# Hybrid stack of LRU, chunked RWKV recurrence and gated convolutional FFNs

A Trainium2 kernel in Tile, and a series of changes to it. Each change is traced through the code, then its result is given.

The kernel runs an LRU layer, an FFN, an RWKV layer and a second FFN over 512 tokens of width 1024. Large products split each fp32 operand into a high and a low F32R part and accumulate in PSUM banks of the tag `bank`. Side work is written as Python generators queued on lanes; `background` adds a rate to `self.due` and advances a lane's generator by one yield for each whole unit, so the rates fix the order in which instructions are traced. In the RWKV part, `prepare` turns `AR` and `BK` into scaled operands, `solve` inverts triangular blocks built from them, and `step` walks the chunks with a running state. Tile derives waits and slot releases from the traced order, so a read sees exactly the writes traced before it.

## The inputs

The reference program's inputs, by name, type and shape:

~~~text
x: float32 [1, 512, 1024]
lru_norm: float32 [1, 1024]
lru_w_in: float32 [1, 1024, 2048]
lru_b_in: float32 [1, 2048]
lru_conv_w: float32 [1, 4, 1024]
lru_conv_b: float32 [1, 1024]
lru_gate_w: float32 [1, 2, 16, 64, 64]
lru_gate_b: float32 [1, 2, 16, 64]
lru_lambda: float32 [1, 1024]
lru_w_out: float32 [1, 1024, 1024]
lru_b_out: float32 [1, 1024]
rwkv_norm: float32 [1, 1024]
rwkv_mix: float32 [1, 6, 1024]
rwkv_w_rkv: float32 [1, 3, 1024, 1024]
rwkv_w0: float32 [1, 1024]
rwkv_w1: float32 [1, 1024, 64]
rwkv_w2: float32 [1, 64, 1024]
rwkv_a0: float32 [1, 1024]
rwkv_a1: float32 [1, 1024, 64]
rwkv_a2: float32 [1, 64, 1024]
rwkv_g1: float32 [1, 1024, 160]
rwkv_g2: float32 [1, 160, 1024]
rwkv_k_k: float32 [1, 1024]
rwkv_k_a: float32 [1, 1024]
rwkv_r_k: float32 [1, 16, 64]
rwkv_ln_w: float32 [1, 1024]
rwkv_ln_b: float32 [1, 1024]
rwkv_w_out: float32 [1, 1024, 1024]
ffn_norm: float32 [2, 1024]
ffn_w_up: float32 [2, 1024, 6144]
ffn_conv_w: float32 [2, 3, 3072]
ffn_conv_b: float32 [2, 3072]
ffn_w_down: float32 [2, 3072, 1024]
final_norm: float32 [1024]
~~~

## The kernel

This version passes the check below. Parts that the changes do not touch are left out, as marked.

~~~python
from contextlib import ExitStack
import concourse.bass as bass
import concourse.tile as tile
from concourse import mybir
from concourse.masks import make_identity
F32 = mybir.dt.float32
F32R = mybir.dt.float32r
AF = mybir.ActivationFunctionType
ALU = mybir.AluOpType
AX = mybir.AxisListType
PSUM = bass.MemoryType.PSUM
DRAM = bass.MemoryType.DRAM
P = 128
D = 1024
T = 512
KB = D // P
DFF = 3072
FB = DFF // P
C = 64
NC = T // C
EPS = 1e-6
GN_EPS = 64e-5
DECAY_C = 0.6065306597126334
N4 = 21
PARAMS = [
    [("lru_b_in", 16), ("lru_conv_w", 32), ("lru_conv_b", 8),
     ("lru_gate_b", 16), ("lru_lambda", 8), ("lru_b_out", 8),
     ("rwkv_norm", 8), ("rwkv_w0", 8), ("rwkv_a0", 8), ("rwkv_k_k", 8)],
    [("rwkv_mix", 48), ("rwkv_k_a", 8), ("rwkv_r_k", 8), ("rwkv_ln_w", 8),
     ("rwkv_ln_b", 8), ("ffn_norm", 16)],
    [("ffn_conv_w0", 72), ("ffn_conv_b0", 24)],
    [("ffn_conv_w1", 72), ("ffn_conv_b1", 24)],
]
class Kernel:
    def __init__(self, ctx, tc, I, out, upto=None):
        self.ctx, self.tc, self.nc, self.I, self.out, self.upto = ctx, tc, tc.nc, I, out, upto
    def mm3(self, ps, w, x, start, stop):
        nc = self.nc
        wh, wl = w
# ... lines 40 to 42 left out
        nc.tensor.matmul(ps, wl, xh, start=False, stop=stop)
    def push(self, task, lane=0):
        self.tasks[lane].append(task)
    def background(self, n, lane=0):
        tasks = self.tasks[lane]
        self.due[lane] += n
        while self.due[lane] >= 1:
            self.due[lane] -= 1
            while tasks and next(tasks[0], None) is None:
                tasks.pop(0)
    def drain(self):
        for lane, tasks in enumerate(self.tasks):
            while tasks:
                self.background(1, lane)
    def bank(self, name="ps"):
        return self.psum.tile([P, 512], F32, tag="bank", name=name, bufs=8)
    def b4(self, dt, shape, name):
        return self.xsp.tile([P] + list(shape), dt, tag="b4", name=name, bufs=N4)
    def pair(self, name):
        t = self.b4(F32R, (2, T), name)
        return t[:, 0], t[:, 1]
    def split(self, src, hi, lo, dve=False):
        (self.nc.vector.tensor_copy if dve else self.nc.scalar.copy)(hi, src)
        self.nc.vector.tensor_tensor(lo, src, hi.bitcast(F32), ALU.subtract)
    def plan_weights(self):
        I = self.I
        plan = []
        def add(w, r0, c0, k=2):
            plan.append((w[r0 : r0 + k * P, c0 : c0 + D // k].rearrange("(k p) c -> p k c", p=P), k))
        def full(w, groups, rows=8):
            for g in groups:
                for k in range(0, rows, 2):
                    add(w, k * P, g * 512)
        def ffn(l):
            up, dn = I["ffn_w_up"][l], I["ffn_w_down"][l]
            def gu(third):
                for sub in range(2):
                    for half in range(2):
                        for k in range(0, 8, 2):
                            add(up, k * P, half * DFF + third * 1024 + sub * 512)
            def dd(third):
                for g in range(2):
                    for k in range(0, 8, 2):
                        add(dn, third * 1024 + k * P, g * 512)
            gu(0)
            gu(1)
            dd(0)
            gu(2)
            dd(1)
            dd(2)
        full(I["lru_w_in"][0], [2, 3, 0, 1])
        full(I["lru_w_out"][0], [0, 1])
        ffn(0)
        for i in (1, 0):
            full(I["rwkv_w_rkv"][0, i], [0, 1])
        for g in range(4):
            for k in range(0, 8, 4):
                add(I["rwkv_w_rkv"][0, 2], k * P, g * 256, 4)
        for h in range(2):
            for g in range(4):
                add(I["rwkv_w_out"][0], h * 512, g * 256, 4)
        ffn(1)
        self.plan = plan
        self.loaded, self.splitted = {}, {}
        self.n_load = self.n_split = self.n_used = 0
    def weights_load(self, upto):
        while self.n_load < min(upto, len(self.plan)):
            i = self.n_load
# ... lines 111 to 114 left out
            self.n_load += 1
    def weights_split(self, upto):
        while self.n_split < min(upto, len(self.plan)):
            i = self.n_split
# ... lines 119 to 132 left out
    def project_gen(self, xs, evac, nob=4, kb=8, kc=2, join=2):
        pss = [self.bank(f"acc{o}") for o in range(nob)]
        n = kb // kc
        for cs in [[c] for c in range(n - join)] + [list(range(max(n - join, 0), n))]:
            ws = [self.next_weights() for _ in cs]
            for o in range(nob):
                for c, (wh, wl) in zip(cs, ws):
                    for k in range(kc):
                        kk = c * kc + k
                        self.mm3(pss[o], (wh[:, k, o * P : (o + 1) * P], wl[:, k, o * P : (o + 1) * P]),
                                 xs[kk], kk == 0, kk == kb - 1)
                        if k % 2:
                            if kk == kb - 1:
                                evac(o, pss[o])
                            last = o == nob - 1 and k == kc - 1 and c == cs[-1]
                            half = len(cs) == 2 and 2 * o + 2 == nob and k == kc - 1 and c == cs[-1]
                            yield c + 1 if last else c if half else 0
    def project(self, *args, after=None, rate=2, rate1=0, **kw):
        for c in self.project_gen(*args, **kw):
            self.background(rate)
            self.background(rate1, 1)
            if c and after:
                after(c - 1)
    def setup(self):
        self.tasks, self.due = ([], []), [0, 0]
        nc, tc, ctx = self.nc, self.tc, self.ctx
        self.const = ctx.enter_context(tc.tile_pool(name="const", bufs=1))
        self.psum = ctx.enter_context(tc.tile_pool(name="psum", bufs=1, space=PSUM))
        self.xsp = ctx.enter_context(tc.tile_pool(name="xsp", bufs=1))
        dram = ctx.enter_context(tc.tile_pool(name="dram", bufs=1, space=DRAM))
        self.xd = dram.tile([P, KB, T], F32, name="xd")
        self.tgd = dram.tile([160, T], F32, name="tgd")
        c = self.const
        self.x = c.tile([P, KB, T], F32, name="x")
        self.ident = c.tile([P, P], F32, name="ident")
        make_identity(nc, self.ident)
        self.inv_d = c.tile([P, 1], F32, name="inv_d")
        nc.vector.memset(self.inv_d, 1.0 / D)
        half = lambda i: slice(i * 64, i * 64 + 64)
        self.masks = ms = [c.tile([P, 2, C], F32, name=f"mask{q}") for q in range(2)]
        for q in range(2):
            nc.gpsimd.memset(ms[q], 1.0)
            for e in range(2):
                for z in range(2):
                    m = ms[q][half(e), z, :]
                    nc.gpsimd.affine_select(m, m, [[1, C]], ALU.is_gt if z != q else ALU.is_ge, 0.0, base=0, channel_multiplier=-1)
        self.mhalf = c.tile([P, 1], F32, name="mhalf")
        nc.vector.memset(self.mhalf, -0.5)
        self.pv = c.tile([P, 4 * P], F32, name="pv")
        self.col = {}
        for g, group in enumerate(PARAMS):
            r = 0
            for name, n in group:
                self.col[name] = g * P + r
                r += n
    def load_params(self):
        nc, I = self.nc, self.I
        raw = self.xsp.tile([P, 4, P], F32, tag="sq", name="pvraw", bufs=3)
# ... lines 191 to 203 left out
    def params_group(self, g):
        ps = self.bank("pvps")
        self.nc.tensor.transpose(ps[:, :P], self.pvraw[:, g, :], self.ident)
        self.nc.vector.tensor_copy(self.pv[:, g * P : (g + 1) * P], ps[:, :P])
    def params_rest(self):
# ... lines 209 to 212 left out
        self.om = self.const.tile([P, 48], F32, name="om")
        self.oka = self.const.tile([P, 8], F32, name="oka")
        self.nkk = self.const.tile([P, 8], F32, name="nkk")
# ... lines 216 to 219 left out
    def vec(self, name, i, n=1):
        c = self.col[name] + i
        return self.pv[:, c : c + n]
    def norm_begin(self):
        self.sqacc = self.xsp.tile([P, T], F32, tag="sq", name="sqacc", bufs=3)
    def norm_block(self, cb, gain, room=None):
        nc = self.nc
        xb = self.x[:, cb, :]
        hi, lo = room or self.pair(f"xs{cb}")
        nc.scalar.mul(hi, xb, gain)
        nc.vector.scalar_tensor_tensor(lo, xb, gain, hi.bitcast(F32), ALU.mult, ALU.subtract)
        if cb == 0:
            nc.scalar.activation(self.sqacc, xb, AF.Square)
        else:
            sq = self.xsp.tile([P, T], F32, tag="sq", name="sq", bufs=3)
            nc.scalar.activation(sq, xb, AF.Square)
            nc.vector.tensor_tensor(self.sqacc, self.sqacc, sq, ALU.add)
        return hi, lo
    def norm_end(self):
# ... lines 239 to 242 left out
        ms = self.xsp.tile([P, 4], F32, tag="ms", name="ms", bufs=2)
        nc.vector.tensor_scalar(ms, ps[:, :4], EPS, None, ALU.add)
        return self.inverse_root(ms)
    def inverse_root(self, ms):
        nc = self.nc
        rs = self.xsp.tile([P, 4], F32, tag="rs", name="rs", bufs=2)
# ... lines 249 to 252 left out
        rb = self.xsp.tile([P, T], F32, tag="sq", name="rb", bufs=3)
        nc.scalar.copy(rb, pb)
        return rb
    def load_x(self):
# ... lines 257 to 259 left out
        ln = self.const.tile([P, 8], F32, name="ln")
        lnr = self.const.tile([8, P], F32, name="lnr")
# ... lines 262 to 270 left out
        self.ssq = self.const.tile([P, 4, 4], F32, name="ssq4")
# ... lines 272 to 281 left out
        def squares(i):
            for b in range(4):
                sq = self.xsp.tile([P, 256], F32, tag="sq", name="sqin", bufs=3)
                self.tc.keep_in_program_order(nc.scalar.activation(sq, xin[i][:, b, :], AF.Square, accum_out=self.ssq[:, b, i : i + 1]))
        return xs, block, squares
    def lru(self):
        nc, tc, I = self.nc, self.tc, self.I
        xs, block, squares = self.load_x()
        with tc.tile_pool(name="lru", bufs=1) as pool:
            def t(tag, bufs, dt=F32, n=T):
                return pool.tile([P, n], dt, tag=tag, name=tag, bufs=bufs)
# ... lines 293 to 297 left out
            gh = pool.tile([P, 2, 8, P], F32R, name="gh")
            gl = pool.tile([P, 2, 8, P], F32R, name="gl")
            nsp, sp, hsp, cb2, nb = (pool.tile([P, 8], F32, name=n) for n in ("nsp8", "sp8", "hsp8", "cb2", "nb"))
            graws = []
            def gate_weights():
                lam = self.vec("lru_lambda", 0, 8)
                y, s, s2 = (pool.tile([P, 8], F32, name=n) for n in ("spy", "sps", "sps2"))
# ... lines 305 to 342 left out
            def first(c):
# ... lines 344 to 351 left out
                elif c == 2:
                    ms = self.xsp.tile([P, 4], F32, tag="ms", name="ms", bufs=2)
# ... lines 354 to 397 left out
            def branch(b, ps):
                yn[b] = t("yn", 4)
                nc.vector.tensor_tensor(yn[b], ps, rbs[0], ALU.mult)
            def gated(bs):
# ... lines 402 to 404 left out
                for b in bs:
# ... lines 406 to 409 left out
                    else:
                        ox = pool.tile([P, 2, T], F32R, tag="out", name="out", bufs=4)
# ... lines 412 to 432 left out
    def ffn(self, l, xs, finish, after=None):
        nc, tc = self.nc, self.tc
        last = l == 1
        with tc.tile_pool(name=f"ffn{l}", bufs=1) as pool:
            def t(tag, bufs, dt=F32, n=T):
                return pool.tile([P, n], dt, tag=tag, name=tag, bufs=bufs)
            rbs = []
            gpads = [pool.tile([P, T + 2], F32, name=f"gpad{i}") for i in range(2)]
# ... lines 441 to 443 left out
            if last:
                xtok = pool.tile([P, 4, D], F32, name="xtok")
# ... lines 446 to 458 left out
            def gate_up(third):
                hid = []
                for sub in range(2):
# ... lines 462 to 473 left out
                    def up(o, ps):
# ... lines 475 to 479 left out
                        else:
                            hx = pool.tile([P, 2, T], F32R, tag="hid", name="hid", bufs=12)
# ... lines 482 to 530 left out
    def lora_weights(self):
        nc, I = self.nc, self.I
        self.lora = {}
        def rows(name):
            return I[name][0].rearrange("(k p) c -> p k c", p=P)
        def scaled(t, raw, vec, i, n):
            v = vec[:, i * 8 : i * 8 + 8].unsqueeze(2).to_broadcast([P, KB, n])
            nc.vector.tensor_tensor(t, raw, v, ALU.mult)
# ... lines 539 to 544 left out
        for key, v in (("wa0", self.om), ("wa1", mix)):
# ... lines 546 to 548 left out
            yield 1
            hi, lo = self.b4(F32R, (KB, P), key), self.b4(F32R, (KB, P), key)
            self.split(t, hi, lo)
            self.lora[key] = (hi, lo)
            yield 1
        g = self.b4(F32, (KB, P), "graw")
        nc.sync.dma_start(g, rows("rwkv_g1")[:, :, 0:P])
        t = self.b4(F32, (KB, 64), "lt")
        scaled(t[:, :, 0:32], gg2, self.om, 5, 32)
        scaled(t[:, :, 32:64], gg2, mix, 5, 32)
        s = self.b4(F32R, (2, KB, 64), "g2")
        self.split(t, s[:, 0], s[:, 1])
        self.lora["g2"] = (s[:, 0], s[:, 1])
        yield 1
        for key, v in (("g0", self.om), ("g1", mix)):
            t = self.b4(F32, (KB, P), "lt")
            scaled(t, g, v, 5, P)
            yield 1
            hi, lo = self.b4(F32R, (KB, P), key), self.b4(F32R, (KB, P), key)
            self.split(t, hi, lo)
            self.lora[key] = (hi, lo)
            yield 1
    def rwkv(self):
        nc, tc = self.nc, self.tc
        x = self.x
        with tc.tile_pool(name="rbig", bufs=1) as big:
            PC = big.tile([P, KB, NC], F32, name="PC")
            selk = big.tile([P, KB, 8], F32, name="selk")
            early = [big.tile([P, 2, 2, T], F32R, tag=f"LT{i}", name=f"early{i}", bufs=1) for i in range(2)]
            again = lambda name, *shape, dt=F32: big.tile([P] + list(shape), dt, tag=name, name=name, bufs=1)
            self.LT = lambda i: again(f"LT{i}", 32, C)
            with tc.tile_pool(name="rl", bufs=1) as pool:
                AR, BK = ([again(f"{part}{i}", 4, 4, 4 * C) for i in range(2)] for part in ("AR", "BK"))
                mk, mr = self.rwkv_lora_k(pool, AR, BK, early)
            LTs = {}
            with tc.tile_pool(name="rk", bufs=1) as pool:
                mv = self.rwkv_krv(pool, mk, mr, AR, BK, PC, selk, LTs)
            with tc.tile_pool(name="rch", bufs=1) as pool:
                return self.rwkv_chunks(pool, mv, AR, BK, PC, selk, LTs, again)
    def mix(self, i, cb, at=None, late=False, dve=False):
        nc, h = self.nc, self.x
        mt = self.xsp.tile([P, T], F32, tag="sq", name="mt", bufs=3)
        v = self.om[:, i * 8 + cb : i * 8 + cb + 1]
        if dve:
            nc.vector.tensor_scalar(mt, h[:, cb, :], v, None, ALU.mult)
        else:
            m = nc.scalar.mul(mt, h[:, cb, :], v)
            if late:
# ... lines 597 to 601 left out
    def mixes(self, i, out):
        for cb in range(len(out), KB):
            out.append(self.mix(i, cb, late=True, dve=i == 0))
            yield 1
    @staticmethod
    def inner(t, b):
        return t[b // 4][:, b % 4, :, C : 3 * C].rearrange("p c (q t) -> p c q t", t=C)
    @staticmethod
    def outer(t, b):
        return t[b // 4][:, b % 4].rearrange("p c (q t) -> p c q t", t=C)[:, :, 0::3, :]
    @staticmethod
    def bytok(t):
        return t.rearrange("p (c q t) -> p c q t", q=2, t=C)
    def rwkv_lora(self, xs):
        nc = self.nc
        self.drain()
        L = self.lora
        w = lambda key, cb: (L[key][0][:, cb, :], L[key][1][:, cb, :])
        ps = {}
        self.mk, rbs = [], []
        def first(*keys):
            for key in keys:
                ps[key] = self.bank("l" + key)
            for cb in range(KB):
                for key in keys:
                    self.mm3(ps[key][0:64] if key == "g2" else ps[key], w(key, cb), xs[cb], cb == 0, cb == KB - 1)
                if cb == 3 and not rbs:
                    rbs.append(self.norm_end())
        def mixes(n):
            for cb in range(len(self.mk), n):
                nc.vector.scalar_tensor_tensor(self.x[:, cb, :], self.x[:, cb, :], self.vec("rwkv_norm", cb), rbs[0], ALU.mult, ALU.mult)
                self.mk.append(self.mix(1, cb))
        first("wa0", "wa1")
        mixes(4)
        first("g0", "g1")
        mixes(7)
        first("g2")
        rb = rbs[0]
        self.first = ps, rb
    def rwkv_lora_k(self, pool, AR, BK, early):
        nc, I = self.nc, self.I
        (ps, rb), mk = self.first, self.mk
        def shifted(cur, old, name):
            f = pool.tile([P, T], F32, tag="lf", name=name, bufs=2)
            g = pool.tile([P, T + 1], F32, tag="lo", name=name, bufs=1)
# ... lines 647 to 651 left out
        tw, ta = pool.tile([P, T], F32R, name="tw"), pool.tile([P, T], F32R, name="ta")
# ... lines 653 to 660 left out
        def gate():
# ... lines 662 to 665 left out
            f2 = pool.tile([P, T], F32, tag="lf", name="lf2", bufs=2)[0:64]
            f3 = pool.tile([P, T + 1], F32, tag="lo", name="lf3", bufs=1)[0:32]
# ... lines 668 to 674 left out
        def second():
            keep = pool.tile([P, 2, C], F32, name="keep")
# ... lines 677 to 691 left out
            for b in range(KB):
# ... lines 693 to 696 left out
                sg = pool.tile([P, T], F32, tag="sg", name="sg", bufs=2)
# ... lines 698 to 714 left out
        self.push(gate())
        self.project(mk, lambda o, ps: nc.scalar.copy(self.outer(BK, o), self.bytok(ps)))
        self.drain()
        return mk, mr
    def rwkv_krv(self, pool, mk, mr, AR, BK, PC, selk, LTs):
        nc = self.nc
        def t(tag, bufs):
            return pool.tile([P, T], F32, tag=tag, name=tag, bufs=bufs)
        sel = pool.tile([P, 4, 8], F32, name="sel")
        nkk = pool.tile([P, KB, 8], F32, name="nkk")
        for m in (sel, selk, nkk):
            nc.gpsimd.memset(m, 0.0)
        for e in range(2):
            hb = slice(e * 64, e * 64 + 64)
            for b in range(4):
                nc.gpsimd.memset(sel[hb, b, 2 * b + e : 2 * b + e + 1], 1.0)
            for b in range(KB):
                c = 2 * (b % 4) + e
                nc.gpsimd.tensor_copy(selk[hb, b, c : c + 1], self.vec("rwkv_r_k", b)[hb])
                nc.gpsimd.tensor_copy(nkk[hb, b, c : c + 1], self.nkk[hb, b : b + 1])
        back = self.b4(F32, (KB, P), "back")
        for b in range(KB):
            psb = self.bank("back")
            nc.tensor.transpose(psb[0:8, 0:P], nkk[:, b, :], self.ident)
            nc.scalar.copy(back[0:8, b, :], psb[0:8, 0:P])
        ppads = [pool.tile([P, NC, C + 1], F32, name=f"ppad{i}") for i in range(2)]
        for pp in ppads:
            nc.vector.memset(pp[:, :, 0:1], 1.0)
        bytok = self.bytok
        def prepare(g):
            ssq = self.bank("ssq")
            for b in range(4):
                sq = t("tmp", 2)
                nc.scalar.activation(bytok(sq), self.outer(BK, g * 4 + b), AF.Square, scale=self.vec("rwkv_k_k", g * 4 + b))
                yield 1
                nc.tensor.matmul(ssq[0:8, :], sel[:, b, :], sq, start=b == 0, stop=b == 3)
            ss = t("tmp", 2)[0:8]
            nc.scalar.copy(ss, ssq[0:8])
            yield 1
            pt = self.bank("sst")
            for c in range(4):
                nc.tensor.transpose(pt[:, c * 8 : c * 8 + 8], ss[:, c * P : (c + 1) * P], self.ident[0:8, 0:8])
            n8 = pool.tile([P, 32], F32, tag="n8", name="n8", bufs=1)
            nc.vector.tensor_scalar(n8, pt[:, 0:32], 1e-24, None, ALU.max)
            nc.vector.reciprocal(n8, n8)
            yield 1
            pr = self.bank("rec")
            for c in range(4):
                nc.tensor.transpose(pr[0:8, c * P : (c + 1) * P], n8[:, c * 8 : c * 8 + 8], self.ident)
            rec = self.b4(F32, (T,), "rec")[0:8]
            nc.scalar.copy(rec, pr[0:8])
            for j in range(4):
                b = g * 4 + j
                pad = ppads[b % 2]
                pp = pad.rearrange("p (c q) t -> p c q t", q=2)
                Lc, rr, a, ko = self.inner(AR, b), self.outer(AR, b), self.inner(BK, b), self.outer(BK, b)
                pinv, fac, kp, kk = t("pinv", 2), t("fac", 1), t("kp", 1), t("tmp", 2)
                nc.scalar.activation(bytok(pinv), Lc, AF.Exp, scale=DECAY_C)
                if g == 0:
                    nc.vector.tensor_scalar(bytok(fac), a, self.vec("rwkv_k_a", b), self.oka[:, b : b + 1], ALU.mult, ALU.add)
                else:
                    nc.scalar.activation(bytok(fac), a, AF.Identity, bias=self.oka[:, b : b + 1], scale=self.vec("rwkv_k_a", b))
                nc.scalar.activation(pp[:, :, :, 1:], Lc, AF.Exp, scale=-DECAY_C)
                yield 1
                pb = self.bank("knb")
                nc.tensor.matmul(pb, back[0:8, b, :], rec, start=True, stop=True)
                (nc.scalar.copy if g else nc.vector.tensor_copy)(rr, pp[:, :, :, 1:])
                nc.vector.tensor_tensor(bytok(kp), ko, bytok(pinv), ALU.mult)
                nc.vector.scalar_tensor_tensor(a, a, self.vec("rwkv_k_k", b), bytok(kp), ALU.mult, ALU.mult)
                yield 1
                nc.vector.tensor_tensor(bytok(kk), ko, bytok(pb), ALU.mult)
                nc.vector.tensor_tensor(ko, bytok(kp), bytok(fac), ALU.mult)
                nc.vector.tensor_tensor(Lc, bytok(kk), pp[:, :, :, 0:C], ALU.mult)
                nc.scalar.copy(PC[:, b, :], pad[:, :, C])
                yield 1
        def ev_r(b, ps):
            rr = self.outer(AR, b)
            nc.vector.tensor_tensor(rr, bytok(ps), rr, ALU.mult)
        def trail(i, out, first):
            gen = self.mixes(i, out)
            return lambda c: [next(gen, None) for _ in range(first if c == 0 else 2)]
        self.push(prepare(0))
        mv = []
        self.project(mk, lambda o, ps: nc.scalar.copy(self.outer(BK, 4 + o), bytok(ps)), after=trail(0, mr, 4), rate=1.2)
        self.push(prepare(1))
        self.push(self.solve(0, AR, BK, LTs), 1)
        self.project(mr, lambda o, ps: ev_r(o, ps), rate=1.2, rate1=0.8)
        self.project(mr, lambda o, ps: ev_r(4 + o, ps), after=trail(2, mv, 2), rate=1.2, rate1=1.4)
        self.tasks[0].extend(self.tasks[1])
        self.tasks[1].clear()
        return mv
    def project_tokens(self, xs, evac):
        nc = self.nc
        pss = [self.bank(f"acc{o}").rearrange("p (e n) -> p e n", e=2) for o in range(2)]
        for c in range(2):
            wh, wl = self.next_weights()
            for b in range(4):
                s = slice(b * P, (b + 1) * P)
                ps = pss[b // 2][:, b % 2, :]
                for k in range(4):
                    kk = c * 4 + k
                    hh, hl = xs[kk]
                    nc.tensor.matmul(ps, hh[:, s], wh[:, k, :], start=kk + b % 2 == 0, stop=False)
                    nc.tensor.matmul(ps, hl[:, s], wh[:, k, :], start=False, stop=False)
                    nc.tensor.matmul(ps, hh[:, s], wl[:, k, :], start=False, stop=kk == 7 and b % 2 == 1)
                    if k % 2:
                        if kk == 7 and b % 2:
                            evac(b // 2, pss[b // 2])
                        yield 1
    def solve(self, H, AR, BK, LTs):
        nc = self.nc
        half = lambda i: slice(i * 64, i * 64 + 64)
        O = self.b4(F32, (32, 32), "O")
        D0 = self.b4(F32, (32, 32), "D0")
        by = lambda t, c, h: t.rearrange("p (c i h) t -> p c i h t", c=4, h=2)[:, c : c + 2, :, h, :]
        for c in range(0, 4, 2):
            for h in range(2):
                pv = self.bank("aab").rearrange("p (c i t) -> p c i t", c=2, t=C)
                for i in range(8):
                    for q in range(2):
                        w = slice((1 + q) * C, (2 + q) * C)
                        o = (half(h), i % 4, c + i // 4, w)
                        nc.tensor.matmul(pv[half(1 - q), i // 4, i % 4, :], BK[H][o], AR[H][o], start=True, stop=True, tile_position=(h * 64, 64 - q * 64))
                    if i % 4 == 3:
                        yield 1
                nc.scalar.copy(by(D0, c, h), pv[:, :, :, 0:32])
                for e in range(2):
                    lo, hi = slice(e * 64, e * 64 + 32), slice(e * 64 + 32, e * 64 + 64)
                    nc.scalar.copy(by(D0, c, h)[hi], pv[hi, :, :, 32:64])
                    nc.vector.tensor_copy(by(O, c, h)[lo], pv[lo, :, :, 32:64])
                yield 1
        A = self.b4(F32, (32, 32), "A")
        nc.vector.transpose(A, D0.rearrange("p u t -> p t u"))
        X = self.b4(F32, (32, 32), "X")
        nc.gpsimd.memset(X, 1.0)
        nc.gpsimd.affine_select(X, X, [[1, 32], [-1, 32]], ALU.is_equal, 0.0, base=0, channel_multiplier=0)
        for s in range(31):
            n, j = 31 - s, s + 1
            tmp = self.xsp.tile([P, T], F32, tag="sq", name="tmp", bufs=3)
            w = tmp[:, : n * j].rearrange("p (n j) -> p n j", j=j)
            nc.vector.tensor_tensor(w, A[:, s + 1 :, s : s + 1].to_broadcast([P, n, j]),
                                    X[:, s : s + 1, 0:j].to_broadcast([P, n, j]), ALU.mult)
            nc.vector.tensor_tensor(X[:, s + 1 :, 0:j], X[:, s + 1 :, 0:j], w, ALU.add)
            yield 1
        LT = LTs[H] = self.LT(H)
        nc.vector.transpose(LT[:, :, 0:32].rearrange("p u t -> p t u"), X)
        xn = self.b4(F32, (32, 32), "XN")
        nc.vector.transpose(xn.rearrange("p u s -> p s u"), X.rearrange("p t s -> p s t"))
        yield 1
        for q in range(2):
            hi = slice(q * 64 + 32, q * 64 + 64)
            nc.scalar.copy(LT[hi, :, 32:64], LT[hi, :, 0:32])
            nc.gpsimd.memset(LT[hi, :, 0:32], 0.0)
        yield 1
        m1 = self.b4(F32, (32, 32), "M1")
        for q in range(2):
            lo, hi = slice(q * 64, q * 64 + 32), slice(q * 64 + 32, q * 64 + 64)
            for g in range(2):
                us = slice(g * 16, g * 16 + 16)
                pv = self.bank("m1p").rearrange("p (u s) -> p u s", s=32)
                for u in range(16):
                    nc.tensor.matmul(pv[hi, u, :], O[lo, g * 16 + u, :], xn[lo, g * 16 + u, :], start=True, stop=True,
                                     tile_position=(q * 64, q * 64 + 32))
                nc.scalar.copy(m1[hi, us, :], pv[hi])
                yield 1
        for q in range(2):
            lo, hi = slice(q * 64, q * 64 + 32), slice(q * 64 + 32, q * 64 + 64)
            for g in range(2):
                us = slice(g * 16, g * 16 + 16)
                pv = self.bank("ltp").rearrange("p (u s) -> p u s", s=32)
                for u in range(16):
                    nc.tensor.matmul(pv[lo, u, :], m1[hi, g * 16 + u, :], LT[hi, g * 16 + u, 32:64], start=True, stop=True,
# ... lines 887 to 889 left out
    def rwkv_chunks(self, pool, mv, AR, BK, PC, selk, LTs, again):
        nc, I = self.nc, self.I
        V = self.x.rearrange("p k t -> p (k t)").rearrange("p (c n) -> p c n", c=4)
        half = lambda i: slice(i * 64, i * 64 + 64)
        states = [pool.tile([P, 4, P], F32, name=f"state{i}") for i in range(2)]
# ... lines 895 to 899 left out
        bons = [pool.tile([P, 4, 8], F32, name=f"bon{i}") for i in range(2)]
        def tokens(g):
            n = g * 256
            return self.project_tokens(mv, lambda e, ps: nc.scalar.copy(V[:, 2 * e : 2 * e + 2, n : n + 256], ps))
        def load_lnw(H):
            t = pool.tile([P, 8, C], F32, tag="lnw", name="lnw", bufs=1)
            nc.sync.dma_start(t.rearrange("p b i -> p (b i)"), I["rwkv_ln_w"][0, H * 512 : H * 512 + 512].unsqueeze(0).to_broadcast([P, 512]))
            lnws.append(t)
        def where(n):
            H, c = n // NC, n % NC
            return H, c, c // 2, c % 2
        def prep_begin(n):
            M, tu = self.b4(F32, (2, 4, P), "M"), self.b4(F32, (2, 4, P), "tu")
            sets[n] = (M, tu[:, 0], tu[:, 1])
        def prep_s(n, h):
            H, c, c2, q = where(n)
            M = sets[n][0]
            ch = slice(q * P, (q + 1) * P)
            ps = four(self.bank("s"))
            for i in range(4):
                nc.tensor.matmul(ps[:, i, :], BK[H][half(h), i, c2, ch], AR[H][half(h), i, c2, ch], start=True, stop=True,
                                 tile_position=(h * 64, 0))
            mask = self.masks[q].rearrange("p z t -> p (z t)").unsqueeze(1).to_broadcast([P, 4, P])
            nc.vector.tensor_tensor(M[:, h], ps, mask, ALU.mult)
        def prep_t(n):
# ... lines 925 to 928 left out
            for i in range(4):
                nc.tensor.transpose(pt[:, i, :], BK[H][:, i, c2, ch], self.ident)
            nc.scalar.copy(tok, pt)
            nc.scalar.copy(uv[half(q)], V[half(q), c2, H * 512 : H * 512 + 512].rearrange("p (i t) -> p i t", t=P))
        def fill(i):
            for lane in range(2):
                self.background(self.fills[lane][i], lane)
        def step(n):
            H, c, c2, q = where(n)
            ch = slice(q * P, (q + 1) * P)
            M, tok, uv = sets.pop(n)
            kh, bh = half(q), half(1 - q)
            S, Sn = states[c % 2], states[1 - c % 2]
            more = n + 1 < 2 * NC
            pe = four(self.bank("pe"))
            for i in range(4):
                for h in range(2):
                    nc.tensor.matmul(pe[:, i, half(h)], M[kh, h, i, :], uv[kh, i, half(h)], start=i + h == 0,
                                     stop=c == 0 and i + h == 4, tile_position=(q * 64, 0))
            if c:
                for i in range(4):
                    nc.tensor.matmul(pe[:, i, :], AR[H][:, i, c2, ch], S[:, i, :], start=False, stop=i == 3)
            e1 = pool.tile([P, 4, P], F32, tag="e1", name="e1", bufs=2)
            nc.scalar.copy(e1, pe)
            if more:
                prep_begin(n + 1)
                prep_s(n + 1, 0)
            fill(0)
            pu = four(self.bank("pu"))
            for i in range(4):
                for h in range(2):
                    nc.tensor.matmul(pu[bh, i, half(h)], LTs[H][bh, c2 * 8 + i * 2 + h, :], e1[bh, i, half(h)], start=True, stop=True,
                                     tile_position=(64 - q * 64, 64 - q * 64))
            nc.scalar.copy(uv[bh], pu[bh])
            if more:
                prep_s(n + 1, 1)
                prep_t(n + 1)
            fill(1)
            if c < NC - 1:
                pd = four(self.bank("pd"))
                for i in range(4):
                    nc.tensor.matmul(pd[:, i, :], tok[:, i, :], uv[:, i, :], start=True, stop=True)
                for h in range(2):
                    s, p = Sn[half(h), :, half(h)], pd[half(h), :, half(h)]
                    w = PC[half(h), H * 4 : H * 4 + 4, c : c + 1].to_broadcast([64, 4, C])
                    if c:
                        nc.vector.tensor_tensor(s, p, S[half(h), :, half(h)], ALU.add)
                        nc.vector.tensor_tensor(s, s, w, ALU.mult)
                    else:
                        nc.vector.tensor_tensor(s, p, w, ALU.mult)
            py = four(self.bank("py"))
            for i in range(4):
                for h in range(2):
                    nc.tensor.matmul(py[kh, i, half(h)], M[bh, h, i, q * 64 : q * 64 + 64], uv[bh, i, half(h)], start=True, stop=True,
                                     tile_position=(64 - q * 64, q * 64))
            if q == 0:
                ytok[H, c2] = pool.tile([P, 4, P], F32, tag="ytok", name="ytok", bufs=3)
            nc.vector.tensor_tensor(ytok[H, c2][kh], py[kh], e1[kh], ALU.add)
            fill(2)
        def tail(H, c2):
            y = ytok[H, c2].rearrange("p b (h i) -> p (b h) i", h=2)
            wide = lambda ap: ap.unsqueeze(2).to_broadcast([P, 8, C])
            sm = lambda name: self.xsp.tile([P, 8, C], F32, tag="sq", name=name, bufs=3)
            mu, var = (pool.tile([P, 8], F32, tag=k, name=k, bufs=2) for k in ("mu", "var"))
# ... lines 993 to 1017 left out
        def bonus(H):
            pn = self.bank("bon")
            for i in range(4):
                b = H * 4 + i
                pr = self.xsp.tile([P, T], F32, tag="sq", name="pr", bufs=3)
                nc.vector.tensor_tensor(self.bytok(pr), self.outer(AR, b), self.outer(BK, b), ALU.mult)
                yield 1
                nc.tensor.matmul(pn[0:8, :], selk[:, b, :], pr, start=i == 0, stop=i == 3)
            bt = self.xsp.tile([P, T], F32, tag="sq", name="bt", bufs=3)
            nc.scalar.copy(bt[0:8, :], pn[0:8, :])
            yield 1
            pt = self.bank("bont")
            for c in range(4):
                nc.tensor.transpose(pt[:, c * 8 : c * 8 + 8], bt[0:8, c * P : (c + 1) * P], self.ident[0:8, 0:8])
            nc.scalar.copy(bons[H], pt[:, 0:32].rearrange("p (c h) -> p c h", h=8))
            yield 1
        def gate_weights():
            tg, tg2, w, w2 = (self.b4(F32, (n,), "g2raw") for n in (T, T, D, D))
            nc.sync.dma_start(tg, self.tgd[0:P, :])
            nc.sync.dma_start(w, I["rwkv_g2"][0, 0:P])
            for e in range(2):
                r = slice(e * 32, e * 32 + 32)
                nc.sync.dma_start(tg2[r], self.tgd[P:160, :])
                nc.sync.dma_start(w2[r], I["rwkv_g2"][0, P:160])
            for _ in range(6):
                yield 1
            tgs = self.pair("tgs")
            self.split(tg, *tgs)
            yield 1
            ts = self.b4(F32R, (T,), "tgs2")[0:64]
            nc.scalar.copy(ts, tg2[0:64])
            nc.vector.tensor_tensor(ts[32:64], tg2[32:64], ts[32:64].bitcast(F32), ALU.subtract)
            g2.extend([tgs, ts])
            yield 1
            for raw, rows in ((w, P), (w2, 64)):
                hi, lo = self.b4(F32R, (D,), "g2h"), self.b4(F32R, (D,), "g2l")
                self.split(raw[0:rows], hi[0:rows], lo[0:rows])
                g2.append((hi, lo))
                yield 1
# ... lines 1057 to 1064 left out
        def gate_mul(b, ps):
            yb = self.xsp.tile([P, T], F32, tag="sq", name="yg", bufs=3)
            nc.vector.tensor_tensor(yb.rearrange("p (c t) -> p c t", c=4), y[:, b], ps.rearrange("p (c t) -> p c t", c=4), ALU.mult)
            if b % 4 == 0:
                yv.append(again(f"BK{b // 4}", 4, 2, T, dt=F32R))
            ys[b] = yv[-1][:, b % 4, 0], yv[-1][:, b % 4, 1]
            self.split(yb, *ys[b])
        def first_half():
            for b in range(4):
                gate_mul(b, gate_mm(b))
                yield 1
            nc.sync.dma_start(xr, self.xd)
            xs = [ys[b] for b in range(4)]
            def ev(b, ps):
                nc.vector.tensor_tensor(xr[:, b, :], xr[:, b, :], ps, ALU.add)
            for g in range(4):
                yield from self.project_gen(xs, lambda o, ps: ev(g * 2 + o, ps), 2, 4, 4)
        N = 2 * NC
        load_lnw(0)
        for g in range(2):
            for i, _ in enumerate(tokens(g)):
                self.background(0.6)
                if g == 0 and i == 8:
                    prep_begin(0)
                    prep_s(0, 0)
                    prep_s(0, 1)
        prep_t(0)
        for g in range(2, 4):
            self.push(tokens(g), 1)
        while self.tasks[0]:
            self.background(1)
            self.background(0.8, 1)
        self.push(bonus(0))
        self.push(self.solve(1, AR, BK, LTs))
        self.push(bonus(1))
        self.push(gate_weights())
        self.fills = (3, 3, 3), (1, 1, 1.5)
        tails = []
        for n in range(N):
            while n == NC - 1 and self.tasks[1]:
                self.background(1, 1)
            if n == NC:
                self.drain()
                self.fills = (1, 1, 1), (1, 0, 1)
            if n == NC + 1:
                load_lnw(1)
            step(n)
# ... lines 1112 to 1119 left out
            if n == NC:
                self.push(first_half(), 1)
        gp = [gate_mm(b) for b in range(4, 8)]
        self.background(6, 1)
        for _ in tails.pop():
            pass
# ... lines 1126 to 1130 left out
        def fin(b, ps):
            nc.vector.tensor_tensor(self.x[:, b, :], xr[:, b, :], ps, ALU.add)
            xs[b] = self.norm_block(b, self.vec("ffn_norm", 8 + b))
        yb = [ys[4 + b] for b in range(4)]
        for g in range(4):
            self.project(yb, lambda o, ps: fin(g * 2 + o, ps), 2, 4, 4)
        return xs
    def dump(self):
        self.nc.sync.dma_start(self.out, self.x)
    def run(self):
        nc = self.nc
        self.setup()
        self.plan_weights()
        xs = self.lru()
        if self.upto == "lru":
            return self.dump()
        hs = []
        def spill(b, t):
            nc.sync.dma_start(self.xd[:, b, :], self.x[:, b, :])
            if b < 4:
                w = t("hid", 12, F32R, 2 * T)
                room = w[:, 0:T], w[:, T:]
            else:
                tag, n = (("ge", 5), ("ge", 5), ("cv", 2), ("un", 2))[b - 4]
                room = t(tag, n, F32R), t(tag, n, F32R)
            hs.append(self.norm_block(b, self.vec("rwkv_norm", b), room))
        self.ffn(0, xs, spill, lambda: self.rwkv_lora(hs))
        if self.upto == "ffn0":
            return self.dump()
        xs = self.rwkv()
        if self.upto == "rwkv":
            return self.dump()
        fgs = []
        def finish(b, g, xt, pool):
            if not fgs:
                fgs.append(pool.tile([P, D], F32, name="fg"))
                nc.gpsimd.dma_start(fgs[0], self.I["final_norm"].unsqueeze(0).to_broadcast([P, D]))
                fgs.append(pool.tile([P, 4, 4], F32, name="fss"))
            fg, ss = fgs[0], fgs[1][:, b]
            half = lambda t, i: t[:, i * 512 : (i + 1) * 512]
            sq = self.xsp.tile([P, T], F32, tag="sq", name="fsq", bufs=3)
            nc.scalar.activation(sq, half(xt, g), AF.Square, accum_out=ss[:, g : g + 1])
            if g == 0:
                return
            nc.vector.tensor_tensor(ss[:, 2:3], ss[:, 0:1], ss[:, 1:2], ALU.add)
            nc.vector.tensor_scalar(ss[:, 2:3], ss[:, 2:3], 1.0 / D, EPS, ALU.mult, ALU.add)
            nc.gpsimd.tensor_tensor(ss[:, 3:4], ss[:, 2:3], self.mhalf, ALU.pow)
            for i in range(2):
                nc.vector.scalar_tensor_tensor(half(xt, i), half(xt, i), ss[:, 3:4], half(fg, i), ALU.mult, ALU.mult)
                (nc.scalar if i else nc.sync).dma_start(half(self.out[0, b * P : (b + 1) * P, :], i), half(xt, i))
        self.ffn(1, xs, finish)
def hybrid_kernel(tc, I, out, upto=None):
    with ExitStack() as ctx:
        Kernel(ctx, tc, I, out, upto).run()
_INS = ["x", "lru_norm", "lru_w_in", "lru_b_in", "lru_conv_w", "lru_conv_b", "lru_gate_w", "lru_gate_b", "lru_lambda",
        "lru_w_out", "lru_b_out", "rwkv_norm", "rwkv_mix", "rwkv_w_rkv", "rwkv_w0", "rwkv_w1", "rwkv_w2", "rwkv_a0",
        "rwkv_a1", "rwkv_a2", "rwkv_g1", "rwkv_g2", "rwkv_k_k", "rwkv_k_a", "rwkv_r_k", "rwkv_ln_w", "rwkv_ln_b",
        "rwkv_w_out", "ffn_norm", "ffn_w_up", "ffn_conv_w", "ffn_conv_b", "ffn_w_down", "final_norm"]
def kernel(**inputs):
# ... lines 1190 to 1194 left out
    for name in _INS:
        a = _np.ascontiguousarray(inputs[name])
        arrays[f"in_{name}_dram"] = a
        aps[name] = nc.dram_tensor(f"in_{name}_dram", a.shape, mybir.dt.from_np(a.dtype), kind="ExternalInput").ap()
    out = nc.dram_tensor("out_0_dram", (1, T, D), F32, kind="ExternalOutput").ap()
    with tile.TileContext(nc) as tc:
        hybrid_kernel(tc, aps, out)
    r = _run(nc, [arrays], core_ids=[0])
    return r.results[0]["out_0_dram"]
~~~

## The check

Each version is built for the chip and then run in the instruction-level simulator with its race detector on. The run must end, and the outputs must be finite and agree with the reference within bounds. A version can fail by a data race (a PSUM bank conflict among them), a semaphore race, a deadlock, NaN or inf, wrong values, a read of memory that it has not written, or a refusal by the build. The simulator fills memory that was never written with NaN and refuses most reads of bytes that still belong to an earlier tile. Tile gives a tile its slot at its first write; tiles of one tag take their slots in the order in which the code first writes them, while other ready work may be reordered; a deadlock over slots is found when the kernel is built.

## Change 1, to the kernel above

~~~diff
--- before.py
+++ after.py
@@ -795,7 +795,7 @@
             return lambda c: [next(gen, None) for _ in range(first if c == 0 else 2)]
         self.push(prepare(0))
         mv = []
-        self.project(mk, lambda o, ps: nc.scalar.copy(self.outer(BK, 4 + o), bytok(ps)), after=trail(0, mr, 4), rate=1.2)
+        self.project(mk, lambda o, ps: nc.scalar.copy(self.outer(BK, 4 + o), bytok(ps)), after=trail(0, mr, 4), rate=1)
         self.push(prepare(1))
         self.push(self.solve(0, AR, BK, LTs), 1)
         self.project(mr, lambda o, ps: ev_r(o, ps), rate=1.2, rate1=0.8)
@@ -1155,11 +1155,7 @@
                 room = t(tag, n, F32R), t(tag, n, F32R)
             hs.append(self.norm_block(b, self.vec("rwkv_norm", b), room))
         self.ffn(0, xs, spill, lambda: self.rwkv_lora(hs))
-        if self.upto == "ffn0":
-            return self.dump()
         xs = self.rwkv()
-        if self.upto == "rwkv":
-            return self.dump()
         fgs = []
         def finish(b, g, xt, pool):
             if not fgs:
@@ -1179,9 +1175,9 @@
                 nc.vector.scalar_tensor_tensor(half(xt, i), half(xt, i), ss[:, 3:4], half(fg, i), ALU.mult, ALU.mult)
                 (nc.scalar if i else nc.sync).dma_start(half(self.out[0, b * P : (b + 1) * P, :], i), half(xt, i))
         self.ffn(1, xs, finish)
-def hybrid_kernel(tc, I, out, upto=None):
+def hybrid_kernel(tc, I, out):
     with ExitStack() as ctx:
-        Kernel(ctx, tc, I, out, upto).run()
+        Kernel(ctx, tc, I, out).run()
 _INS = ["x", "lru_norm", "lru_w_in", "lru_b_in", "lru_conv_w", "lru_conv_b", "lru_gate_w", "lru_gate_b", "lru_lambda",
         "lru_w_out", "lru_b_out", "rwkv_norm", "rwkv_mix", "rwkv_w_rkv", "rwkv_w0", "rwkv_w1", "rwkv_w2", "rwkv_a0",
         "rwkv_a1", "rwkv_a2", "rwkv_g1", "rwkv_g2", "rwkv_k_k", "rwkv_k_a", "rwkv_r_k", "rwkv_ln_w", "rwkv_ln_b",
~~~

The change lowers the lane-0 `rate` of the last `mk` projection in `rwkv_krv` from 1.2 to 1 and removes two `upto` exits and the `upto` argument of `hybrid_kernel`. Two things are to be checked: whether `prepare(0)` issues its last writes to `AR[0]` and `BK[0]` before `solve(0)` issues matmuls that read them, and whether each `ev_r` multiply follows the copy into `rr` it scales.

`prepare(0)` has 18 yields: four for the squares, two for the norm, three for each of four blocks. Block 3 gets its `rr` copy and its new `a` in advance 17, its new `ko` and `Lc` in advance 18. `project_gen` yields 16 times, so `rate=1` leaves two advances. `self.due` starts at `[0, 0]`, and the printed calls before this add whole numbers.

At yield 1 of the first `mr` projection lane 0 issues advance 17; lane 1 holds 0.8 and starts nothing. At yield 2 lane 0 issues advance 18, and only then does `background(rate1, 1)` reach 1.6 and start `solve(0)`. Its matmuls are traced after the last write, and Tile makes them wait.

`ev_r` runs just before yields 10, 12, 14 and 16. Blocks 0 to 3 have their copies by yield 1. Lane 0 ends that projection at 16 + 19 = 35 advances, which is advance 17 of `prepare(1)`; its copies sit in advances 8, 11, 14 and 17, before every multiply of the second projection.

Verdict: it passes the check.

Result: the version passed the check.

## Change 2, to the kernel above

~~~diff
--- before.py
+++ after.py
@@ -795,10 +795,10 @@
             return lambda c: [next(gen, None) for _ in range(first if c == 0 else 2)]
         self.push(prepare(0))
         mv = []
-        self.project(mk, lambda o, ps: nc.scalar.copy(self.outer(BK, 4 + o), bytok(ps)), after=trail(0, mr, 4), rate=1.2)
+        self.project(mk, lambda o, ps: nc.scalar.copy(self.outer(BK, 4 + o), bytok(ps)), after=trail(0, mr, 4), rate=1)
         self.push(prepare(1))
         self.push(self.solve(0, AR, BK, LTs), 1)
-        self.project(mr, lambda o, ps: ev_r(o, ps), rate=1.2, rate1=0.8)
+        self.project(mr, lambda o, ps: ev_r(o, ps), rate=1.2, rate1=1.6)
         self.project(mr, lambda o, ps: ev_r(4 + o, ps), after=trail(2, mv, 2), rate=1.2, rate1=1.4)
         self.tasks[0].extend(self.tasks[1])
         self.tasks[1].clear()
~~~

In `rwkv_krv` the change lowers `rate` of the last `mk` projection from 1.2 to 1 and raises `rate1` of the first `mr` projection from 0.8 to 1.6. Two things are to be checked: whether every read of `early[0]` precedes the first write of `LT` in `solve(0)`, and whether `prepare(0)` issues its last writes to `AR[0]` and `BK[0]` before `solve(0)` reads them.

`early[0]` and the `LT` of `solve(0)` share the tag `LT0` with `bufs=1`. `solve` spends 12 advances on its first matmuls and 31 on the loop, so `LT` is first written in advance 44. Lane 1 gets 25.6 in the first `mr` projection and reaches 44 at yield 14 of the second. Tile frees the slot only after all accessors of `early[0]`, so this write cannot land under a reader.

`prepare(0)` needs 18 advances, and 16 yields at `rate=1` issue 16. `self.due` starts at `[0, 0]` and the printed calls before this add whole numbers. At yield 1 of the first `mr` projection lane 0 issues advance 17, which rewrites `a` of block 3. Lane 1 then holds 1.6 and issues advance 1 of `solve(0)`, whose matmuls read blocks 0 to 3 of `AR[0]`. Advance 18, which writes `Lc` of block 3, comes at yield 2.

So the matmuls of advance 1 take block 3 with `Lc` still an exponent. In them the growth `exp(DECAY_C * Lc)` in `a` does not meet the decay in `pp`. `A` carries it, and the 31 dependent steps multiply it until `w` in `tmp` leaves the fp32 range.

Verdict: it produces NaN or inf.

Result: the version produced NaN or inf.

~~~text
NonfiniteError: tmp_5258 has 24 nonfinite elements, 0.09765625%
~~~

## Change 3, to the kernel above

~~~diff
--- before.py
+++ after.py
@@ -743,11 +743,29 @@
         bytok = self.bytok
         def prepare(g):
             ssq = self.bank("ssq")
-            for b in range(4):
-                sq = t("tmp", 2)
-                nc.scalar.activation(bytok(sq), self.outer(BK, g * 4 + b), AF.Square, scale=self.vec("rwkv_k_k", g * 4 + b))
-                yield 1
-                nc.tensor.matmul(ssq[0:8, :], sel[:, b, :], sq, start=b == 0, stop=b == 3)
+            for j in range(4):
+                b = g * 4 + j
+                pad = ppads[b % 2]
+                pp = pad.rearrange("p (c q) t -> p c q t", q=2)
+                Lc, rr, a, ko = self.inner(AR, b), self.outer(AR, b), self.inner(BK, b), self.outer(BK, b)
+                sq, pinv, fac, kp = t("tmp", 2), t("pinv", 2), t("fac", 1), t("kp", 1)
+                nc.scalar.activation(bytok(pinv), Lc, AF.Exp, scale=DECAY_C)
+                nc.scalar.activation(bytok(sq), ko, AF.Square, scale=self.vec("rwkv_k_k", b))
+                if g == 0:
+                    nc.vector.tensor_scalar(bytok(fac), a, self.vec("rwkv_k_a", b), self.oka[:, b : b + 1], ALU.mult, ALU.add)
+                else:
+                    nc.scalar.activation(bytok(fac), a, AF.Identity, bias=self.oka[:, b : b + 1], scale=self.vec("rwkv_k_a", b))
+                nc.scalar.activation(pp[:, :, :, 1:], Lc, AF.Exp, scale=-DECAY_C)
+                yield 1
+                nc.tensor.matmul(ssq[0:8, :], sel[:, j, :], sq, start=j == 0, stop=j == 3)
+                nc.vector.tensor_tensor(bytok(kp), ko, bytok(pinv), ALU.mult)
+                nc.vector.scalar_tensor_tensor(a, a, self.vec("rwkv_k_k", b), bytok(kp), ALU.mult, ALU.mult)
+                yield 1
+                (nc.scalar.copy if g else nc.vector.tensor_copy)(rr, pp[:, :, :, 1:])
+                nc.vector.tensor_tensor(Lc, ko, pp[:, :, :, 0:C], ALU.mult)
+                nc.vector.tensor_tensor(ko, bytok(kp), bytok(fac), ALU.mult)
+                nc.scalar.copy(PC[:, b, :], pad[:, :, C])
+                yield 1
             ss = t("tmp", 2)[0:8]
             nc.scalar.copy(ss, ssq[0:8])
             yield 1
@@ -763,30 +781,15 @@
                 nc.tensor.transpose(pr[0:8, c * P : (c + 1) * P], n8[:, c * 8 : c * 8 + 8], self.ident)
             rec = self.b4(F32, (T,), "rec")[0:8]
             nc.scalar.copy(rec, pr[0:8])
+            yield 1
             for j in range(4):
                 b = g * 4 + j
-                pad = ppads[b % 2]
-                pp = pad.rearrange("p (c q) t -> p c q t", q=2)
-                Lc, rr, a, ko = self.inner(AR, b), self.outer(AR, b), self.inner(BK, b), self.outer(BK, b)
-                pinv, fac, kp, kk = t("pinv", 2), t("fac", 1), t("kp", 1), t("tmp", 2)
-                nc.scalar.activation(bytok(pinv), Lc, AF.Exp, scale=DECAY_C)
-                if g == 0:
-                    nc.vector.tensor_scalar(bytok(fac), a, self.vec("rwkv_k_a", b), self.oka[:, b : b + 1], ALU.mult, ALU.add)
-                else:
-                    nc.scalar.activation(bytok(fac), a, AF.Identity, bias=self.oka[:, b : b + 1], scale=self.vec("rwkv_k_a", b))
-                nc.scalar.activation(pp[:, :, :, 1:], Lc, AF.Exp, scale=-DECAY_C)
-                yield 1
+                Lc = self.inner(AR, b)
                 pb = self.bank("knb")
                 nc.tensor.matmul(pb, back[0:8, b, :], rec, start=True, stop=True)
-                (nc.scalar.copy if g else nc.vector.tensor_copy)(rr, pp[:, :, :, 1:])
-                nc.vector.tensor_tensor(bytok(kp), ko, bytok(pinv), ALU.mult)
-                nc.vector.scalar_tensor_tensor(a, a, self.vec("rwkv_k_k", b), bytok(kp), ALU.mult, ALU.mult)
-                yield 1
-                nc.vector.tensor_tensor(bytok(kk), ko, bytok(pb), ALU.mult)
-                nc.vector.tensor_tensor(ko, bytok(kp), bytok(fac), ALU.mult)
-                nc.vector.tensor_tensor(Lc, bytok(kk), pp[:, :, :, 0:C], ALU.mult)
-                nc.scalar.copy(PC[:, b, :], pad[:, :, C])
-                yield 1
+                nc.vector.tensor_tensor(Lc, Lc, bytok(pb), ALU.mult)
+                if j % 2:
+                    yield 1
         def ev_r(b, ps):
             rr = self.outer(AR, b)
             nc.vector.tensor_tensor(rr, bytok(ps), rr, ALU.mult)
@@ -795,10 +798,10 @@
             return lambda c: [next(gen, None) for _ in range(first if c == 0 else 2)]
         self.push(prepare(0))
         mv = []
-        self.project(mk, lambda o, ps: nc.scalar.copy(self.outer(BK, 4 + o), bytok(ps)), after=trail(0, mr, 4), rate=1.2)
+        self.project(mk, lambda o, ps: nc.scalar.copy(self.outer(BK, 4 + o), bytok(ps)), after=trail(0, mr, 4), rate=1.4)
         self.push(prepare(1))
         self.push(self.solve(0, AR, BK, LTs), 1)
-        self.project(mr, lambda o, ps: ev_r(o, ps), rate=1.2, rate1=0.8)
+        self.project(mr, lambda o, ps: ev_r(o, ps), rate=1.2, rate1=1.2)
         self.project(mr, lambda o, ps: ev_r(4 + o, ps), after=trail(2, mv, 2), rate=1.2, rate1=1.4)
         self.tasks[0].extend(self.tasks[1])
         self.tasks[1].clear()
@@ -845,13 +848,13 @@
                 yield 1
         A = self.b4(F32, (32, 32), "A")
         nc.vector.transpose(A, D0.rearrange("p u t -> p t u"))
+        tmp = D0.rearrange("p u t -> p (u t)")
         X = self.b4(F32, (32, 32), "X")
         nc.gpsimd.memset(X, 1.0)
         nc.gpsimd.affine_select(X, X, [[1, 32], [-1, 32]], ALU.is_equal, 0.0, base=0, channel_multiplier=0)
         for s in range(31):
             n, j = 31 - s, s + 1
-            tmp = self.xsp.tile([P, T], F32, tag="sq", name="tmp", bufs=3)
-            w = tmp[:, : n * j].rearrange("p (n j) -> p n j", j=j)
+            w = tmp[:, s % 2 * 512 : s % 2 * 512 + n * j].rearrange("p (n j) -> p n j", j=j)
             nc.vector.tensor_tensor(w, A[:, s + 1 :, s : s + 1].to_broadcast([P, n, j]),
                                     X[:, s : s + 1, 0:j].to_broadcast([P, n, j]), ALU.mult)
             nc.vector.tensor_tensor(X[:, s + 1 :, 0:j], X[:, s + 1 :, 0:j], w, ALU.add)
@@ -1142,8 +1145,6 @@
         self.setup()
         self.plan_weights()
         xs = self.lru()
-        if self.upto == "lru":
-            return self.dump()
         hs = []
         def spill(b, t):
             nc.sync.dma_start(self.xd[:, b, :], self.x[:, b, :])
~~~

The change moves most per-block work in `prepare` ahead of the norm, scales `Lc` by `pb` afterwards, makes `D0` the scratch of `solve`, alters two rates and drops one `upto` exit. Two things are to be checked: whether `ko`, `a` and `Lc` hold the intended values at each read, including those by `solve(0)`, and whether the `b4` slots suffice while `D0` stays live through the loop.

Each block takes three advances in the new loop. The first reads raw `Lc` for both exponentials, raw `ko` for `sq` and raw `a` for `fac`. The second forms `kp` from `ko`, then rewrites `a`. The third writes `Lc` as `ko` times `pp[:, :, :, 0:C]` before `ko` becomes `kp` times `fac`. The last loop multiplies `Lc` by `pb`, giving the same product as the old `kk` path. That is 12 + 3 + 2 = 17 advances; 16 yields at `rate=1.4` issue 22, so `prepare(0)` is wholly traced before `solve(0)` is even pushed. In the first `mr` projection lane 0 gets 19 advances, so `prepare(1)` ends there too, before any `ev_r` of blocks 4 to 7.

`solve` now holds four `b4` slots through its loop: `O`, `D0`, `A` and `X`. In the first `mr` projection the four `mr` entries in `b4`, `back` and `rec` make 10. In the second, `mr` and `mv` together hold at most ten, which makes 14. In `rwkv_chunks` eight `mv` entries and two sets of `M` and `tu` make 16. These counts, which leave out the weight tiles that also take `b4` slots, stay under `N4 = 21`.

`w` needs at most 16 × 16 = 256 elements, and each half of `D0` has 512. `D0` is transposed into `A` before the first `w`.

Verdict: it passes the check.

Result: the version passed the check.
